# A change to a kernel

A Trainium2 kernel in raw Bass. Each change is traced through the code before it is run; then its result is given, and at the end why.

## The inputs

From the reference program:

~~~python
D_MODEL = 1024
BATCH = 1
SEQ = 256
DEPTH = 1
DEC_BATCH = 8
DEC_SEQ = 16
PAST_LEN = 128
CHUNK = 64
D_RNN = D_MODEL
N_LRU_BLOCKS = 16
LRU_BLOCK = D_RNN // N_LRU_BLOCKS
CONV_WIDTH = 4
LRU_C = 8.0
MLP_CHUNK = 128
N_MLP_GROUPS = 4
MLP_GROUP_DIM = D_MODEL // 8
D_MLP = N_MLP_GROUPS * MLP_GROUP_DIM
SPLITS = (D_RNN, 2 * D_RNN, 2 * D_RNN + D_MLP, 2 * D_RNN + 2 * D_MLP, 2 * D_RNN + 2 * D_MLP + D_MODEL)
N_IN = 2 * D_RNN + 2 * D_MLP + 2 * D_MODEL
N_EXPERTS = 32
TOP_K = 4
D_EXPERT = D_MODEL
SWIGLU_LIMIT = 7.0
SWIGLU_ALPHA = 1.702
MOE_BLOCK = 128
RMS_EPS = 1e-6
LN_EPS = 1e-5
kernel_name = "hawk_gmlp_moe_streaming_step"
_drawn_inputs = setup_inputs
def setup_inputs(seed: int = 0) -> dict:
    key = jax.random.key(seed)
    ks = iter(jax.random.split(key, 40))
    def nrm(shape, scale):
        return jax.random.normal(next(ks), shape, jnp.float32) * scale
    u_a = jax.random.uniform(next(ks), (DEPTH, D_RNN), jnp.float32, minval=0.9, maxval=0.999)
    return {
        "x_prompt": nrm((BATCH, SEQ, D_MODEL), 1.0),
        "x_sample": nrm((DEC_BATCH, DEC_SEQ, D_MODEL), 1.0),
        "state_conv": nrm((DEPTH, DEC_BATCH, CONV_WIDTH - 1, D_RNN), 1.0),
        "state_h": nrm((DEPTH, DEC_BATCH, D_RNN), 0.5),
        "norm1_g": 1.0 + nrm((DEPTH, D_MODEL), 0.02),
        "w_in": nrm((DEPTH, D_MODEL, N_IN), D_MODEL ** -0.5),
        "conv_w": nrm((DEPTH, CONV_WIDTH, D_RNN), CONV_WIDTH ** -0.5),
        "conv_b": nrm((DEPTH, D_RNN), 0.01),
        "w_rg": nrm((DEPTH, N_LRU_BLOCKS, LRU_BLOCK, LRU_BLOCK), LRU_BLOCK ** -0.5),
        "b_rg": nrm((DEPTH, D_RNN), 0.01),
        "w_ig": nrm((DEPTH, N_LRU_BLOCKS, LRU_BLOCK, LRU_BLOCK), LRU_BLOCK ** -0.5),
        "b_ig": nrm((DEPTH, D_RNN), 0.01),
        "lru_lambda": jnp.log(u_a) - jnp.log1p(-u_a),
        "ln_v_g": 1.0 + nrm((DEPTH, D_MLP), 0.02),
        "ln_v_b": nrm((DEPTH, D_MLP), 0.01),
        "w_s": nrm((DEPTH, N_MLP_GROUPS, MLP_CHUNK, MLP_CHUNK), MLP_CHUNK ** -0.5),
        "b_s": 1.0 + nrm((DEPTH, N_MLP_GROUPS, MLP_CHUNK), 0.1),
        "w_proj_a": nrm((DEPTH, D_RNN, D_MODEL), D_RNN ** -0.5),
        "w_proj_b": nrm((DEPTH, D_MLP, D_MODEL), D_MLP ** -0.5),
        "w_out": nrm((DEPTH, D_MODEL, D_MODEL), D_MODEL ** -0.5),
        "norm2_g": 1.0 + nrm((DEPTH, D_MODEL), 0.02),
        "w_router": nrm((DEPTH, D_MODEL, N_EXPERTS), D_MODEL ** -0.5),
        "b_router": nrm((DEPTH, N_EXPERTS), 0.01),
        "w_gate_up": nrm((DEPTH, N_EXPERTS, D_MODEL, 2 * D_EXPERT), D_MODEL ** -0.5),
        "b_gate_up": nrm((DEPTH, N_EXPERTS, 2 * D_EXPERT), 0.01),
        "w_down": nrm((DEPTH, N_EXPERTS, D_EXPERT, D_MODEL), D_EXPERT ** -0.5),
        "b_down": nrm((DEPTH, N_EXPERTS, D_MODEL), 0.01),
        "final_norm_g": 1.0 + nrm((D_MODEL,), 0.02),
    }
def setup_inputs(seed=0):
    import zlib
    import numpy as np
    out = dict(_drawn_inputs(seed))
    spreads = {}
    factors = {'b_rg': 23.801,
     'b_ig': 15.854,
     'ln_v_g': 2.831,
     'ln_v_b': 4.607,
     'b_gate_up': 8.0,
     'b_down': 8.0,
     'final_norm_g': 9.685}
    for name, (base, spread) in spreads.items():
        noise = np.random.default_rng([zlib.crc32(name.encode()), seed]).standard_normal(out[name].shape)
        drawn = base * np.exp(spread * noise) if base else spread * noise
        out[name] = __import__('jax').numpy.asarray(drawn.astype(out[name].dtype))
    for name, factor in factors.items():
        out[name] = (out[name] * factor).astype(out[name].dtype)
    return out
~~~

## The kernel

This version passes the check below. Parts that the changes do not touch are left out, as marked.

~~~python
from contextlib import ExitStack
import concourse.bass as bass
from concourse import mybir
ALU = mybir.AluOpType
ACT = mybir.ActivationFunctionType
F32 = mybir.dt.float32
F32R = mybir.dt.float32r
BF16 = mybir.dt.bfloat16
I32 = mybir.dt.int32
U32 = mybir.dt.uint32
AX_X = mybir.AxisListType.X
P = 128
D = 1024
CB = D // P
SEQ = 256
ST, SF = 8, 16
T = SEQ + ST * SF
TT = T // P
CW = 4
PADP = CW - 1 + SEQ
PADS = CW - 1 + SF
DM = 512
MG = DM // P
# ... lines 24 to 26 left out
RMS_EPS, LN_EPS = 1e-6, 1e-5
KB = 4
UC = 512
MIX_RING = 2
MIX_SPLIT = 3
# ... lines 32 to 36 left out
Z_U = 2
PB_U = Z_U + 2 * NZ
# ... lines 39 to 63 left out
N2_R = CONVW_R + CW * CB
ROWS = N2_R + CB
LOGIT_BANKS = (4, 5, 7)
POS_BANKS, COUNT_BANK = (4, 1, 0), 5
def hawk_gmlp_moe_streaming_step(
    nc, x_prompt, x_sample, state_conv, state_h, norm1_g, w_in, conv_w, conv_b, w_rg, b_rg, w_ig, b_ig,
# ... lines 70 to 72 left out
):
    base = (nc.sbuf_base + 31) // 32 * 32
    with ExitStack() as ctx:
        def at(name, offset, shape, dt=F32):
            return nc.alloc_sbuf_tensor_at(name, shape, dt, offset=base + offset)
        def sem(name):
            return ctx.enter_context(nc.semaphore(name))
        split_h = at("split_h", 0, [P, MIX_SPLIT, KB, UC], F32R)
        split_l = at("split_l", 24576, [P, MIX_SPLIT, KB, UC], F32R)
        raw = at("raw", 49152, [P, MIX_RING, KB, UC])
        wexp = [at(f"wexp{i}", offset, [P, 2 * D]) for i, offset in enumerate(RING_AT)]
        x_in = at("x_in", 126976, [P, TT, D])
# ... lines 85 to 87 left out
        wst = at("wst", 88064, [P, 2, MG, P])
        lng = at("lng", 92160, [P, DM])
        lnb = at("lnb", 79872, [P, DM])
        bsb = at("bsb", 71680, [P, MG, P])
        tmp = at("tmp", 94208, [P, CB // 2, T])
        state_out = at("state_out", 102400, [36, D])
        act_h = at("act_h", 102400, [P, CB, T], F32R)
        act_l = at("act_l", 114688, [P, CB, T], F32R)
        xt = at("xt", 102400, [P, CB, P])
        g1 = at("g1", 106496, [P, 2, UC])
        u1 = at("u1", 110592, [P, 2, UC])
        out_h = at("out_h", 106496, [P, D], F32R)
        out_l = at("out_l", 110592, [P, D], F32R)
        ga = at("ga", 126976, [P, CB, T])
        mrg_h = at("mrg_h", 126976, [P, CB, T], F32R)
        xc = at("xc", 139264, [P, CB, T])
        mrg_l = at("mrg_l", 139264, [P, CB, T], F32R)
# ... lines 105 to 110 stand in the diff
        gate_b = at("gate_b", 163840, [P, CB, T])
        ws_raw = at("ws_raw", 163840, [P, 2, MG, P])
        state_in = at("state_in", 172032, [32, D])
        pos_q = at("pos_q", 180224, [P, TT, NE])
        pos_o = at("pos_o", 180608, [P, TT, 1 + 3 * NE])
        iota_t = at("iota_t", 172032, [P, T])
        pick_tg = at("pick_tg", 181792, [P, T], F32R)
# ... lines 118 to 127 left out
        xpad = at("xpad", 176128, [P, CB, PADP + ST * PADS])
        yb_h = at("yb_h", 176128, [P, MG, T], F32R)
        yb_l = at("yb_l", 182272, [P, MG, T], F32R)
        bias_raw = at("bias_raw", 176128, [2 * NE, 2 * D])
        yt = at("yt", 176128, [P, CB, T])
        u = at("u", 189440, [P, MG, T])
        v = at("v", 195584, [P, TT, DM])
        y = at("y", 189440, [P, TT, D])
        lruw = at("lruw", 201728, [P, 2, CB, P])
        fnb = at("fnb", 205824, [P, D])
        rows = at("rows", 209920, [ROWS, P])
        ident = at("ident", 210432, [P, P])
        iota_s = at("iota_s", 209920, [P, P])
        cols = at("cols", 210944, [P, N2_R])
# ... lines 142 to 147 left out
        h0 = small[:, 0:64].rearrange("p (c b) -> p c b", b=ST)
        st8 = small[:, 64:128]
# ... lines 150 to 176 left out
        xn2 = at("xn2", 126976, [P, TT, D])
        squares = at("squares", 201728, [P, D])
        squares3 = at("squares3", 126976, [P, 2, UC])
        lam8 = small[:, 128:152]
        bn = small[:, 152:170].rearrange("p (t k) -> p t k", k=6)
        bnm = small[:, 170:176].rearrange("p (t k) -> p t k", k=2)
        rt = small[:, 192:256]
# ... lines 184 to 190 stand in the diff
        exp_landed = [sem(f"exp_landed{i}") for i in range(RINGS)]
# ... lines 192 to 198 stand in the diff
            sem("lam_in"), sem("lam_exp"), sem("lam_ln_in"), sem("lam_ln"), sem("lam_ready"))
        z_ready, z_evac, conv_done = sem("z_ready"), sem("z_evac"), sem("conv_done")
        gates_mm, gates_read, decay_ready, mult_in, mult_ready, lru_ready, scanned = (
            sem("gates_mm"), sem("gates_read"), sem("decay_ready"), sem("mult_in"), sem("mult_ready"),
            sem("lru_ready"), sem("scanned"))
        vmix_read = sem("vmix_read")
        v_mm, v_read, ln_in, ln_out, v_ready = sem("v_mm"), sem("v_read"), sem("ln_in"), sem("ln_out"), sem("v_ready")
        ws_turned, ws_ready, vmix_mm, yb_ready = sem("ws_turned"), sem("ws_ready"), sem("vmix_mm"), sem("yb_ready")
        pb_mm, pb_read, pa_mm, mrg_ready, wo_mm, y_ready = (
            sem("pb_mm"), sem("pb_read"), sem("pa_mm"), sem("mrg_ready"), sem("wo_mm"), sem("y_ready"))
        st_packed, st_turned, st_ready = sem("st_packed"), sem("st_turned"), sem("st_ready")
        sq2, r2_in, r2_out, xn2_ready, y_turned, yt_ready, wr_loaded, wr_ready = (
            sem("sq2"), sem("r2_in"), sem("r2_out"), sem("xn2_ready"), sem("y_turned"), sem("yt_ready"),
            sem("wr_loaded"), sem("wr_ready"))
        logits_mm, top_ready, top_exp, mask_ready, pos_mm, post_mm, gat3_ready, gtab_ready = (
            sem("logits_mm"), sem("top_ready"), sem("top_exp"), sem("mask_ready"), sem("pos_mm"),
            sem("post_mm"), sem("gat3_ready"), sem("gtab_ready"))
        quarters_mm, quarters_ready = sem("quarters_mm"), sem("quarters_ready")
        gat_ready = sem("gat_ready")
        pick_ready, pick_used, sel_ready, sel_used = (
            sem("pick_ready"), sem("pick_used"), sem("sel_ready"), sem("sel_used"))
        order_ready, table_ready, column_ready, column_seen = (
            sem("order_ready"), sem("table_ready"), sem("column_ready"), sem("column_seen"))
        gathered, xt_ready, tg_ready, pick_tg_ready, out_ready, combined, y_added, gcol_ready = (
            sem("gathered"), sem("xt_ready"), sem("tg_ready"), sem("pick_tg_ready"), sem("out_ready"), sem("combined"),
            sem("y_added"), sem("gcol_ready"))
        wexp_used, gu_mm, clipped, up_clipped, silu_done, act_ready, act_turned, act_t_high, act_t_low = (
            sem("wexp_used"), sem("gu_mm"), sem("clipped"), sem("up_clipped"), sem("silu_done"), sem("act_ready"),
            sem("act_turned"), sem("act_t_high"), sem("act_t_low"))
        out_high, gate_ready = sem("out_high"), sem("gate_ready")
        r3_mean = sem("r3_mean")
        pick_early, xt_first, gates_first = sem("pick_early"), sem("xt_first"), sem("gates_first")
        last_mm, last_high, last_low, last_combined, last_added = (
            sem("last_mm"), sem("last_high"), sem("last_low"), sem("last_combined"), sem("last_added"))
        sq3, r3_in, r3_out, out_final, stored = (
            sem("sq3"), sem("r3_in"), sem("r3_out"), [sem(f"out_final{t}") for t in range(TT)], sem("stored"))
        def halves(w):
            return w.rearrange("o (h j p) n -> (o h) p j n", j=KB, p=P)
# ... lines 237 to 254 left out
        def wait_part(eng, ready, parts, k, i, unit):
            if i < parts - 1:
                eng.wait_ge(ready, (parts - 1) * k + i + 1)
            else:
                eng.wait_ge(unit_used, unit + 1)
        samp_pad = xpad[:, :, PADP:].rearrange("p c (b j) -> p c b j", j=PADS)
        block = ctx.enter_context(nc.Block())
        @block.sync
        def _(sp):
            for t in range(2):
                sp.dma_start(x_in[:, t, :], x_prompt[:, t * P:(t + 1) * P, :].rearrange("o p d -> (o p) d")).then_inc(x_loaded[t], 16)
            sp.dma_start(x_in[:, 2, :], x_sample.rearrange("b s d -> (b s) d")).then_inc(x_loaded[2], 16)
# ... lines 267 to 280 stand in the diff
                if n in (PA_U + 1, PA_U + 3, PA_U + 5, PA_U + 7):
                    sp.wait_ge(st_packed, 2)
                    load_expert((n - PA_U - 1) // 2)
            sp.wait_ge(yb_ready, 1)
            sp.wait_ge(stored, 16)
            for t in range(2):
                sp.dma_start(y[:, t, :], x_prompt[:, t * P:(t + 1) * P, :].rearrange("o p d -> (o p) d")).then_inc(y_loaded, 16)
# ... lines 288 to 291 left out
            sp.wait_ge(low_done, MIX_U - 1)
            load_expert(6)
            sp.wait_ge(low_done, MIX_U)
            load_expert(7)
            sp.wait_ge(unit_used, MIX_U - 2)
# ... lines 297 to 303 left out
            sp.wait_ge(unit_used, MIX_U - 1)
            load_expert(10)
            load_expert(11)
            sp.wait_ge(unit_used, MIX_U)
# ... lines 308 to 337 left out
        def _(pool):
            step = [0]
            def link(ins):
                step[0] += 1
                ins.then_inc(pool_step, 1)
                pool.wait_ge(pool_step, step[0])
            link(pool.memset(ident[:], 0.0))
            pool.affine_select(out=ident[:], in_=ident[:], compare_op=ALU.not_equal, fill=1.0, base=0,
                               pattern=[[-1, P]], channel_multiplier=1).then_inc(const_ready, 1)
            pool.memset(lruw[:], 0.0).then_inc(zeroed, 1)
# ... lines 348 to 353 stand in the diff
                               w_s[:, :, 0:SF, 0:SF].rearrange("o g t s -> t (o g) s")).then_inc(ws_loaded, 16)
            for k, w in enumerate((w_rg, w_ig)):
                for q in range(2):
                    pool.dma_start(lruw[64 * q:64 * q + 64, k, :, 64 * q:64 * q + 64],
                                   w.rearrange("o (c q) i j -> q i (o c) j", q=2)[q]).then_inc(lruw_loaded, 16)
            pool.dma_start(lng[:], ln_v_g.broadcast_to([P, DM])).then_inc(ln_loaded, 16)
            pool.dma_start(lnb[:], ln_v_b.broadcast_to([P, DM])).then_inc(ln_loaded, 16)
            pool.dma_start(bsb[:], b_s.broadcast_to([P, MG, P])).then_inc(ln_loaded, 16)
# ... lines 362 to 365 left out
            for k in range(2):
                pool.wait_ge(ws_ready, k + 1)
                pool.affine_select(out=wst[:, k], in_=wst[:, k], compare_op=ALU.is_ge, fill=0.0, base=0,
                                   pattern=[[0, MG], [1, P]], channel_multiplier=-1).then_inc(const_ready, 1)
            pool.wait_ge(rows_copied, 1)
# ... lines 371 to 379 left out
            pool.affine_select(out=onehot[:], in_=onehot[:], compare_op=ALU.not_equal, fill=1.0, base=-3 * NE,
                               pattern=[[-1, NE]], channel_multiplier=1).then_inc(const_ready, 1)
            pool.dma_start(brb[:], b_router.broadcast_to([P, NE])).then_inc(late_loaded, 16)
            pool.wait_ge(gates_mm, 4)
            pool.dma_start(fnb[:], final_norm_g.rearrange("(o d) -> o d", o=1).broadcast_to([P, D])).then_inc(fnb_loaded, 16)
            pool.wait_ge(unit_used, PA_U)
# ... lines 386 to 391 left out
            pool.wait_ge(const_ready, 5)
# ... lines 393 to 395 left out
            pool.iota(gtab[:, :, :, 1], pattern=[[P, TT], [0, NE]], base=0, channel_multiplier=1,
                      allow_small_or_imprecise_dtypes=True).then_inc(const_ready, 1)
# ... lines 398 to 445 left out
                pool.nop()
            prepare(groups_on * OVER_GROUP + LAST, LAST)
        @block.scalar
        def _(act):
            def high(n):
                act.wait_ge(mix_landed[n % MIX_RING], 16 * (n // MIX_RING + 1))
                if n >= MIX_SPLIT:
# ... lines 453 to 463 stand in the diff
                act.wait_ge(xs_turned, c + 1)
                act.activation(act_h[:, c, :], ps[:, c, 0:T], ACT.Identity, scale=cols[:, G1_R + c:G1_R + c + 1]).then_inc(xn_high, 1)
            high(1)
            high(2)
            act.wait_ge(lam_in, 1)
            act.activation(st8[:, 24:32], st8[:, 16:24], ACT.Exp).then_inc(lam_exp, 1)
            act.wait_ge(lam_ln_in, 1)
            act.activation(st8[:, 40:48], st8[:, 32:40], ACT.Ln).then_inc(lam_ln, 1)
            def evacuate(c):
                for b in range(4):
                    wait_part(act, z_ready, 4, c, b, Z_U + 2 * c + 1)
                    src = ps[:, 4 * (c % 3 % 2) + b, 0:T]
                    if c < 2:
                        act.activation(xpad[:, 4 * c + b, CW - 1:PADP], src[:, 0:SEQ], ACT.Identity)
                        act.activation(samp_pad[:, 4 * c + b, :, CW - 1:],
# ... lines 479 to 483 left out
            def sigmoids(hf):
                for k, (dst, r) in enumerate(((lru_r, BRG_R), (lru_i, BIG_R))):
                    act.wait_ge(gates_mm, 2 * hf + k + 1)
                    for b in range(4):
# ... lines 488 to 491 left out
                        i_ = act.activation(dst[:, b], ps[:, bank, 0:T], ACT.Sigmoid, bias=cols[:, col:col + 1])
                    i_.then_inc(gates_read, 1)
            def decays(hf):
                act.wait_ge(lam_ready, 1)
                act.wait_ge(gates_read, 2 * hf + 1)
                for b in range(4):
                    act.activation(lru_a[:, b], lru_r[:, b], ACT.Exp, scale=st8[:, 48 + 4 * hf + b:49 + 4 * hf + b])
                for b in range(4):
                    i_ = act.activation(lru_r[:, b], lru_r[:, b], ACT.Tanh, scale=st8[:, 56 + 4 * hf + b:57 + 4 * hf + b])
                i_.then_inc(decay_ready, 1)
            def roots(hf):
                act.wait_ge(mult_in, hf + 1)
                act.activation(lru_r[:], lru_r[:], ACT.Sqrt).then_inc(mult_ready, 1)
            high(3)
            for t in range(TT):
                wait_part(act, v_mm, TT, 0, t, 1)
# ... lines 508 to 510 left out
            act.activation(st8[:, 12:15], st8[:, 8:11], ACT.Sqrt).then_inc(ln_out, 1)
            for c in range(NZ):
                if c in (6, 7):
                    roots(c - 6)
                high(Z_U + 2 * c + 3)
                evacuate(c)
                high(Z_U + 2 * c + 4)
# ... lines 518 to 522 left out
            act.preload_act_table(ACT.Sqrt)
# ... lines 524 to 534 left out
            def normalise(t):
                act.activation(xn2[:, t, :], y[:, t, :], ACT.Copy, scale=rt[:, 8 + t:9 + t]).then_inc(xn2_ready, 1)
# ... lines 537 to 544 left out
            act.activation(rt[:, 8:10], rt[:, 4:6], ACT.Sqrt).then_inc(r2_out, 1)
# ... lines 546 to 548 left out
            act.wait_ge(unit_used, MIX_U)
# ... lines 550 to 554 left out
            act.activation(rt[:, 10:11], rt[:, 6:7], ACT.Sqrt).then_inc(r2_out, 1)
# ... lines 556 to 562 left out
            def evacuate_tokens(it, halves_):
                for k in halves_:
                    act.wait_ge(gathered, it * 2 + (k + 1))
                    for c in range(4):
                        i_ = act.activation(xt[:, 4 * k + c, :], ps[:, 4 + k, c * P:(c + 1) * P], ACT.Copy, scale=n2c[:, 4 * k + c:4 * k + c + 1])
                    i_.then_inc(xt_ready, 1)
            def experts_pass(it, used, loads, last):
                for j in range(2):
                    act.wait_ge(clipped, it * 2 + (j + 1))
                    act.activation(g1[:, j], g1[:, j], ACT.Silu, scale=ALPHA).then_inc(silu_done, 1)
                if last:
                    act.preload_act_table(ACT.Sqrt)
# ... lines 575 to 581 left out
                if last:
                    for c in range(2):
                        act.wait_ge(last_mm, c + 1)
                        act.activation(out_h[:, UC * c:UC * c + UC], ps[:, 6 + c, :], ACT.Copy, scale=gate_now[:, 0:1]).then_inc(last_high, 1)
                    return
                act.wait_ge(wexp_used, used + EXP_U * loads)
                act.activation(out_h[:], ps[:, 6:8, :].rearrange("p a b -> p (a b)"), ACT.Copy, scale=gate_now[:, 0:1]).then_inc(out_high, 1)
            act.wait_ge(stored, 5 * 16)
            act.wait_ge(gathered, 2)
            for c in range(4, CB):
                i_ = act.activation(xt[:, c, :], ps[:, 3, (c - 4) * P:(c - 3) * P], ACT.Copy, scale=n2c[:, c:c + 1])
# ... lines 593 to 610 left out
            for ts in (slice(0, 2), slice(2, 3)):
                act.wait_ge(r3_in, 1 if ts.start == 0 else 2)
                act.activation(rt[:, 40 + ts.start:40 + ts.stop], rt[:, 44 + ts.start:44 + ts.stop], ACT.Sqrt).then_inc(r3_out, 1)
        @block.vector
        def _(dve):
            step = [0]
            def link(ins):
                step[0] += 1
                ins.then_inc(dve_step, 1)
                dve.wait_ge(dve_step, step[0])
            def low(n):
# ... lines 622 to 644 stand in the diff
                i_.then_inc(xn_ready, 1)
                if c == 3:
# ... lines 647 to 652 stand in the diff
            link(dve.tensor_scalar(pos_, neg, 0.0, None, ALU.max))
            dve.tensor_tensor(neg, neg, lam, ALU.min).then_inc(lam_in, 1)
            dve.wait_ge(lam_exp, 1)
            dve.tensor_scalar(one, st8[:, 24:32], 1.0, None, ALU.add).then_inc(lam_ln_in, 1)
            dve.wait_ge(lam_ln_in, 1)
            link(dve.tensor_scalar(dif, one, -1.0, None, ALU.add))
            link(dve.scalar_tensor_tensor(out=lam8[:, 16:24], in0=dif, scalar=0.0, in1=st8[:, 24:32], op0=ALU.is_equal, op1=ALU.mult))
            link(dve.tensor_scalar(dif, dif, 1e-30, None, ALU.max))
            link(dve.reciprocal(dif, dif))
            link(dve.tensor_tensor(dif, dif, st8[:, 24:32], ALU.mult))
            dve.wait_ge(lam_ln, 1)
            link(dve.tensor_tensor(dif, dif, st8[:, 40:48], ALU.mult))
            link(dve.tensor_tensor(dif, dif, lam8[:, 16:24], ALU.add))
            link(dve.tensor_tensor(dif, dif, pos_, ALU.add))
            dve.tensor_scalar(st8[:, 48:56], dif, -8.0, None, ALU.mult)
            dve.tensor_scalar(st8[:, 56:64], dif, 8.0, None, ALU.mult).then_inc(lam_ready, 1)
            def conv(k):
                for c in range(CB):
                    wk = cols[:, CONVW_R + CB * k + c:CONVW_R + CB * k + c + 1]
                    for src, dst in ((xpad[:, c, k:k + SEQ], xc[:, c, 0:SEQ]),
                                     (samp_pad[:, c, :, k:k + SF], xc[:, c, SEQ:T].rearrange("p (b s) -> p b s", s=SF))):
                        if k == 0:
                            i_ = dve.tensor_scalar(dst, src, wk, cols[:, CBIAS_R + c:CBIAS_R + c + 1], ALU.mult, ALU.add)
                        else:
                            i_ = dve.scalar_tensor_tensor(out=dst, in0=src, scalar=wk, in1=dst, op0=ALU.mult, op1=ALU.add)
                link(i_)
            def lru(hf):
                cs = slice(4 * hf, 4 * hf + 4)
                dve.wait_ge(gates_read, 2 * hf + 2)
                link(dve.tensor_tensor(lru_i[:], lru_i[:], xc[:, cs], ALU.mult))
                dve.wait_ge(decay_ready, hf + 1)
                link(dve.tensor_tensor(tmp[:], lru_a[:], lru_a[:], ALU.mult))
                link(dve.scalar_tensor_tensor(out=lru_r[:], in0=tmp[:], scalar=1.0, in1=lru_r[:], op0=ALU.add, op1=ALU.mult))
# ... lines 686 to 691 left out
                link(dve.tensor_tensor(tmp[:, :, 0:ST], first_a, h0[:, cs, :], ALU.mult))
                link(dve.tensor_tensor(first_i, first_i, tmp[:, :, 0:ST], ALU.add))
                dve.memset(first_a, 0.0)
                link(dve.memset(lru_a[:, :, 0:1], 0.0))
                link(dve.tensor_tensor_scan(xc[:, cs].rearrange("p c t -> p (c t)"), lru_a[:].rearrange("p c t -> p (c t)"),
                                            lru_i[:].rearrange("p c t -> p (c t)"), 0.0, ALU.mult, ALU.add))
                dve.tensor_copy(pack[:, cs, 27:28], xc[:, cs, SEQ - 1:SEQ])
                dve.tensor_copy(pack[:, cs, 28:36], xc[:, cs, SEQ:T].rearrange("p c (b s) -> p c b s", s=SF)[:, :, :, SF - 1]).then_inc(st_packed, 1)
                link(dve.tensor_tensor(ga[:, cs], xc[:, cs], ga[:, cs], ALU.mult))
            def lru_split(hf):
                cs = slice(4 * hf, 4 * hf + 4)
                dve.wait_ge(unit_used, PB_U)
                link(dve.tensor_copy(act_h[:, cs], ga[:, cs]))
                dve.tensor_tensor(act_l[:, cs], ga[:, cs], act_h[:, cs].bitcast(F32), ALU.subtract).then_inc(lru_ready, 1)
                dve.wait_ge(lru_ready, hf + 1)
            low(3)
# ... lines 708 to 714 left out
            link(dve.tensor_scalar(st8[:, 8:8 + TT], bnm[:, :, 1], LN_EPS, None, ALU.add))
            dve.reciprocal(st8[:, 8:8 + TT], st8[:, 8:8 + TT]).then_inc(ln_in, 1)
            low(4)
            dve.wait_ge(ln_out, 1)
            for t in range(TT):
                i_ = dve.tensor_scalar(v[:, t, :], v[:, t, :], bnm[:, t, 0:1], st8[:, 12 + t:13 + t], ALU.subtract, ALU.mult)
            link(i_)
            dve.wait_ge(ln_loaded, 48)
            link(dve.tensor_tensor(v[:], v[:], lng[:].unsqueeze(1).broadcast_to([P, TT, DM]), ALU.mult))
            dve.tensor_tensor(v[:], v[:], lnb[:].unsqueeze(1).broadcast_to([P, TT, DM]), ALU.add).then_inc(v_ready, 1)
            def gate_mix():
                for g in range(MG):
                    dve.wait_ge(vmix_mm, g + 1)
                    s_p = tmp[:, g, :]
                    dve.tensor_tensor(s_p[:, 0:SEQ].rearrange("p (n t) -> p n t", t=P), ps[:, 4 + g, 0:SEQ].rearrange("p (n t) -> p n t", t=P),
                                      bsb[:, g, :].unsqueeze(1).broadcast_to([P, 2, P]), ALU.add)
                    i_ = dve.tensor_tensor(s_p[:, SEQ:T].rearrange("p (b s) -> p b s", s=SF), ps[:, 4 + g, SEQ:T].rearrange("p (b s) -> p b s", s=SF),
                                           bsb[:, g, 0:SF].unsqueeze(1).broadcast_to([P, ST, SF]), ALU.add)
# ... lines 733 to 735 left out
            for c in range(NZ):
# ... lines 737 to 739 left out
                if c == 7:
                    link(dve.tensor_copy(yb_h[:], u[:]))
                    dve.tensor_tensor(yb_l[:], u[:], yb_h[:].bitcast(F32), ALU.subtract).then_inc(yb_ready, 1)
                    lru(1)
                low(Z_U + 2 * c + 3)
                if c == 2:
                    dve.wait_ge(z_evac, 4 + 8)
                    dve.wait_ge(const_ready, 2)
# ... lines 748 to 751 left out
                if c == 4:
# ... lines 753 to 755 left out
                    link(dve.tensor_copy(pack[:, :, 3:27].rearrange("p c (b k) -> p c b k", k=CW - 1), samp_pad[:, :, :, SF:]))
                low(Z_U + 2 * c + 4)
            lru_split(0)
            lru_split(1)
            low(PB_U + 3)
            for k in range(2):
# ... lines 762 to 765 left out
                low(PB_U + 4 + k)
            for k in range(2):
                for b in range(4):
# ... lines 769 to 775 left out
                    dve.tensor_tensor(mrg_l[:, c, :], gate_a[:, c, :], mrg_h[:, c, :].bitcast(F32), ALU.subtract).then_inc(mrg_ready, 1)
# ... lines 777 to 781 left out
            def add_mix(k, t):
                wait_part(dve, wo_mm, TT, k, t, WO_U + 2 * k + 1)
                dve.tensor_tensor(y[:, t, UC * k:UC * k + UC], y[:, t, UC * k:UC * k + UC], ps[:, 4 * (1 - k) + t, :],
                                  ALU.add).then_inc(y_ready, 1)
            def mean_square(ts, squared_parts, done):
# ... lines 787 to 790 left out
                dve.reciprocal(rt[:, 4 + n:4 + m], rt[:, 4 + n:4 + m]).then_inc(r2_in, 1)
# ... lines 792 to 809 left out
            dve.tensor_tensor(wr[:], wr[:], n2c.unsqueeze(2).broadcast_to([P, CB, NE]), ALU.mult).then_inc(wr_ready, 1)
# ... lines 811 to 826 left out
            dve.wait_ge(const_ready, 6)
# ... lines 828 to 864 left out
            dve.tensor_tensor(gat_t[2 * NE:3 * NE, :], ps[2 * NE:3 * NE, 6, 0:T], gat_t[2 * NE:3 * NE, :].bitcast(F32),
                              ALU.subtract).then_inc(gat_ready, 1)
            link(dve.scalar_tensor_tensor(out=key[:], in0=iota_s[:, 0:NE], scalar=-1.0 / 64, in1=cnt[:], op0=ALU.mult, op1=ALU.add))
# ... lines 868 to 872 left out
            link(dve.tensor_reduce(rank[:], larger[:], AX_X, ALU.add))
# ... lines 874 to 876 left out
            link(dve.tensor_reduce(order_f[:], ranked[:], AX_X, ALU.add))
            dve.tensor_copy(order_i[:], order_f[:]).then_inc(order_ready, 1)
            def over_counts():
                link(dve.memset(cap[:, 0], float(SLOTS)))
                for r, more in ((WIDE_RANK, 32), (SOLO_RANKS[0], 64), (SOLO_RANKS[1], 64), (NARROW_RANK, -32)):
                    link(dve.tensor_scalar(cap[:, 1], rank[:], float(r), float(more), ALU.is_equal, ALU.mult))
                    link(dve.tensor_tensor(cap[:, 0], cap[:, 0], cap[:, 1], ALU.add))
                for j in range(1, 3):
                    i_ = dve.tensor_scalar(cap[:, j], cap[:, 0], float(OVER_STEP * j), None, ALU.add)
                link(i_)
                for j in range(3):
                    i_ = dve.tensor_tensor(pos_o[:, :, 1 + j * NE:1 + (j + 1) * NE], pos_q[:],
                                           cap[:, j].unsqueeze(1).broadcast_to([P, TT, NE]), ALU.subtract)
# ... lines 890 to 893 left out
                link(dve.tensor_tensor_scan(over_v[:], over_v[:], flat_found, 0.0, ALU.mult, ALU.add))
# ... lines 895 to 897 left out
                link(dve.tensor_reduce(group_n[:], groups[:], AX_X, ALU.add))
                dve.tensor_copy(cnt_i[:], group_n[:])
                link(dve.tensor_tensor(flat_found, flat_found, over_v[:], ALU.mult))
            def over_tables(row):
                    flat_found = found[:].rearrange("p j e -> p (j e)")
                    for dst, idx in ((over_q, iota_s[0:1, 1:3 * NE + 1].unsqueeze(1).broadcast_to([1, OVER_ROWS, 3 * NE])),
# ... lines 904 to 908 left out
                        link(dve.tensor_reduce(over_f[0:1, row:row + OVER_ROWS], over_eq[:], AX_X, ALU.add))
# ... lines 910 to 914 left out
            def add_to_tokens(it, t):
                dve.wait_ge(combined, it * TT + (t + 1))
                b = COMBINE_BANKS[t]
                dve.tensor_tensor(y[:, t, :], y[:, t, :], ps[:, b:b + 2, :].rearrange("p a b -> p (a b)"), ALU.add).then_inc(y_added, 1)
            def experts_pass(it, used, loads, split, table_row=None):
# ... lines 920 to 923 left out
                for j in range(2):
# ... lines 925 to 932 left out
                    dve.scalar_tensor_tensor(out=u1[:, j], in0=u1[:, j], scalar=1.0, in1=g1[:, j],
                                             op0=ALU.add, op1=ALU.mult).then_inc(act_ready, 1)
# ... lines 935 to 939 left out
                if not split:
                    dve.wait_ge(gate_ready, it + 1)
                    for c in range(2):
                        dve.wait_ge(last_high, c + 1)
                        dve.scalar_tensor_tensor(out=out_l[:, UC * c:UC * c + UC], in0=ps[:, 6 + c, :], scalar=gate_now[:, 0:1],
                                                 in1=out_h[:, UC * c:UC * c + UC].bitcast(F32), op0=ALU.mult, op1=ALU.subtract).then_inc(last_low, 1)
# ... lines 946 to 949 left out
                dve.scalar_tensor_tensor(out=out_l[:], in0=ps[:, 6:8, :].rearrange("p a b -> p (a b)"), scalar=gate_now[:, 0:1],
                                         in1=out_h[:].bitcast(F32), op0=ALU.mult, op1=ALU.subtract).then_inc(out_ready, 1)
# ... lines 952 to 965 left out
            for n in range(2 * TT):
                c, t = n // TT, n % TT
                dve.wait_ge(last_combined, n + 1)
                dve.tensor_tensor(y[:, t, UC * c:UC * c + UC], y[:, t, UC * c:UC * c + UC], ps[:, 2 * t + c, :], ALU.add).then_inc(last_added, 1)
            for ts in (slice(0, 2), slice(2, 3)):
                n, m = ts.start, ts.stop
                dve.wait_ge(sq3, TT + m)
                link(dve.tensor_tensor(rt[:, 44 + n:44 + m], rt[:, 32 + n:32 + m], rt[:, 32 + TT + n:32 + TT + m], ALU.add))
                link(dve.tensor_scalar(rt[:, 44 + n:44 + m], rt[:, 44 + n:44 + m], 1.0 / D, RMS_EPS, ALU.mult, ALU.add))
                dve.reciprocal(rt[:, 44 + n:44 + m], rt[:, 44 + n:44 + m]).then_inc(r3_in, 1)
            dve.wait_ge(fnb_loaded, 16)
            for t, roots in ((0, 1), (1, 1), (2, 2)):
                dve.wait_ge(r3_out, roots)
                dve.scalar_tensor_tensor(out=y[:, t, :], in0=y[:, t, :], scalar=rt[:, 40 + t:41 + t], in1=fnb[:],
                                         op0=ALU.mult, op1=ALU.mult).then_inc(out_final[t], 1)
        @block.tensor
        def _(pe):
            def three(out, a_h, a_l, b_h, b_l, start, stop):
                pe.matmul(out, a_h, b_h, start=start, stop=False)
# ... lines 985 to 1010 stand in the diff
                    if before:
                        before(b)
                    for j in range(KB):
                        cols_ = slice(b * P, (b + 1) * P)
                        i_ = three(ps[:, bank + b, 0:T], split_h[:, slot, j, cols_], split_l[:, slot, j, cols_],
                                   x_h[:, k_blocks + j, :], x_l[:, k_blocks + j, :], start and j == 0, stop and j == KB - 1)
                    if b == 3:
                        i_.then_inc(unit_used, 1)
# ... lines 1019 to 1035 stand in the diff
                    channel_unit((Z_U + 2 * c_in_group + h) % MIX_SPLIT, KB * h, 4 * (c_in_group % 2), (act_h, act_l), h == 0, h == 1,
                                 z_ready if h else None, bank_wait if h == 0 else None)
# ... lines 1038 to 1046 stand in the diff
                    if hf == 0:
                        pe.wait_ge(z_evac, 4 * (6 + k))
                    elif k == 0:
                        pe.wait_ge(vmix_read, 1)
                    else:
                        pe.wait_ge(z_evac, 4 * 8)
                    for b in range(4):
                        i_ = pe.matmul(ps[:, 4 * (1 - k) + b, 0:T], lruw[:, k, 4 * hf + b, :], xc[:, 4 * hf + b, :], start=True, stop=True)
                    i_.then_inc(gates_mm, 1)
            pe.wait_ge(conv_done, 1)
            pe.wait_ge(lruw_loaded, 64)
            lru_gates(0)
            pe.wait_ge(v_ready, 1)
            pe.wait_ge(const_ready, 4)
            pe.wait_ge(gates_read, 1)
            for g in range(MG):
                for t in range(TT):
                    i_ = pe.matmul(ps[:, 4 + g, t * P:(t + 1) * P], v[:, t, g * P:(g + 1) * P], wst[:, t // 2, g, :], start=True, stop=True)
                i_.then_inc(vmix_mm, 1)
            z_chunk(6, 0, 12 + Z_U, lambda b: pe.wait_ge(gates_read, 2))
            lru_gates(1)
            z_chunk(7, 1, 14 + Z_U, lambda b: pe.wait_ge(gates_read, 3))
            z_chunk(8, 2, 16 + Z_U, lambda b: pe.wait_ge(gates_read, 4))
            pe.wait_ge(yb_ready, 1)
            for k in range(2):
                pe.wait_ge(low_done, PB_U + k + 1)
                pe.wait_ge(z_evac, 4 * (9 + k))
                channel_unit((PB_U + k) % MIX_SPLIT, 0, 4 * (1 - k), (yb_h, yb_l), True, True, pb_mm)
            for k in range(2):
                for h in range(2):
                    n = PA_U + 2 * k + h
                    pe.wait_ge(lru_ready, h + 1)
                    pe.wait_ge(low_done, n + 1)
                    channel_unit(n % MIX_SPLIT, KB * h, 4 * (1 - k), (act_h, act_l), h == 0, h == 1, pa_mm if h else None,
                                 (lambda b: pe.wait_ge(pb_read, 4 * k + b + 1)) if h == 0 else None)
            def mix_tokens(k, h, t, js=range(KB)):
                n = WO_U + 2 * k + h
                pe.wait_ge(low_done, n + 1)
                pe.wait_ge(mrg_ready, 4 * (h + 1))
                for j in js:
                    ts_ = slice(t * P, (t + 1) * P)
                    i_ = three(ps[:, 4 * (1 - k) + t, :], mrg_h[:, KB * h + j, ts_], mrg_l[:, KB * h + j, ts_],
                               split_h[:, n % MIX_SPLIT, j, :], split_l[:, n % MIX_SPLIT, j, :],
                               h == 0 and j == 0, h == 1 and j == KB - 1)
                if js[-1] == KB - 1:
                    if t == TT - 1:
                        i_.then_inc(unit_used, 1)
                    elif h:
                        i_.then_inc(wo_mm, 1)
            def turn_tokens(k, t):
# ... lines 1097 to 1099 left out
                for c in range(4):
                    i_ = pe.transpose(ps[:, 4 + t, c * P:(c + 1) * P], y[:, t, UC * k + c * P:UC * k + (c + 1) * P], ident[:])
# ... lines 1102 to 1110 left out
            for c in range(CB):
                i_ = pe.transpose(ps[0:36, 4 * (c // 4) + 3, (c % 4) * P:(c % 4 + 1) * P], pack[:, c, :], ident[:])
# ... lines 1113 to 1132 left out
            pe.wait_ge(const_ready, 5)
# ... lines 1134 to 1144 left out
            def first_tokens(t, cs):
# ... lines 1146 to 1150 left out
                for c in cs:
# ... lines 1152 to 1158 left out
            pe.wait_ge(const_ready, 6)
# ... lines 1160 to 1323 left out
~~~

## The check

Each version is built for the chip and then run in the instruction-level simulator with its race detector on. The run must end, and the outputs must be finite and agree with the reference within bounds. A version can fail by a data race, a semaphore race, a deadlock, NaN or inf, wrong values, a read of memory that it has not written, or a refusal by the build. The simulator fills memory that was never written with NaN and refuses most reads of bytes that still belong to an earlier tile.

## Change 1, to the kernel above

~~~diff
--- before.py
+++ after.py
@@ -105,6 +105,7 @@
         act_t = at("act_t", 176128, [P, CB, P])
         gate_a = at("gate_a", 151552, [P, CB, T])
         xs = at("xs", 151552, [P, TT, D])
+        scale = at("scale", 139264, [P, TT, P])
         bias_hl = at("bias_hl", 114688, [2 * NE, 2 * D], F32R)
         bdn = at("bdn", 184320, [3 * NE, D])
         bdn_hl = at("bdn_hl", 122880, [3 * NE, D], F32R)
@@ -184,7 +185,7 @@
         n2c = small[:, 256:264]
         ps = ctx.enter_context(nc.psum_tensor("ps", [P, 8, 512], F32))
         x_loaded, rows_loaded = [sem(f"x_loaded{t}") for t in range(TT)], sem("rows_loaded")
-        lruw_loaded, ws_loaded, ln_loaded = sem("lruw_loaded"), sem("ws_loaded"), sem("ln_loaded")
+        state_loaded, lruw_loaded, ws_loaded, ln_loaded = sem("state_loaded"), sem("lruw_loaded"), sem("ws_loaded"), sem("ln_loaded")
         late_loaded, y_loaded, bias_loaded = sem("late_loaded"), sem("y_loaded"), sem("bias_loaded")
         fnb_loaded = sem("fnb_loaded")
         mix_landed = [sem(f"mix_landed{i}") for i in range(MIX_RING)]
@@ -192,7 +193,8 @@
         high_done, low_done, unit_used = sem("high_done"), sem("low_done"), sem("unit_used")
         const_ready, pool_step, dve_step = sem("const_ready"), sem("pool_step"), sem("dve_step")
         zeroed = sem("zeroed")
-        squared, rstd_in, rstd_out, xs_ready = sem("squared"), sem("rstd_in"), sem("rstd_out"), sem("xs_ready")
+        squared, rstd_in, rstd_out, scale_ready = sem("squared"), sem("rstd_in"), sem("rstd_out"), sem("scale_ready")
+        state_turned, state_copied, low_first = sem("state_turned"), sem("state_copied"), sem("low_first")
         rows_turned, rows_copied, xs_turned, xn_high, xn_ready = (
             sem("rows_turned"), sem("rows_copied"), sem("xs_turned"), sem("xn_high"), sem("xn_ready"))
         lam_in, lam_exp, lam_ln_in, lam_ln, lam_ready = (
@@ -267,14 +269,15 @@
             for r, a in ((G1_R, norm1_g), (CBIAS_R, conv_b), (BRG_R, b_rg), (BIG_R, b_ig), (LAM_R, lru_lambda), (N2_R, norm2_g)):
                 sp.dma_start(rows[r:r + CB, :], a.rearrange("o (c p) -> (o c) p", p=P)).then_inc(rows_loaded, 16)
             sp.dma_start(rows[CONVW_R:N2_R, :], conv_w.rearrange("o k (c p) -> (o k c) p", p=P)).then_inc(rows_loaded, 16)
-            sp.dma_start(state_in[0:24, :], state_conv.rearrange("o b k d -> (o b k) d")).then_inc(rows_loaded, 16)
-            sp.dma_start(state_in[24:32, :], state_h.rearrange("o b d -> (o b) d")).then_inc(rows_loaded, 16)
             def load_expert(n):
                 sp.dma_start(exp_slot(n), exp_unit(n % 2, n // 2)).then_inc(exp_landed[n], 16)
             for n in range(MIX_U):
                 if n >= MIX_RING:
                     sp.wait_ge(low_done, n - MIX_RING + 1)
                 sp.dma_start(raw[:, n % MIX_RING], mix_unit(n)).then_inc(mix_landed[n % MIX_RING], 16)
+                if n == 0:
+                    sp.dma_start(state_in[0:24, :], state_conv.rearrange("o b k d -> (o b k) d")).then_inc(state_loaded, 16)
+                    sp.dma_start(state_in[24:32, :], state_h.rearrange("o b d -> (o b) d")).then_inc(state_loaded, 16)
                 if n == PA_U:
                     sp.wait_ge(v_ready, 1)
                     sp.dma_start(new_v_sample.rearrange("o b s d -> (o b s) d"), v[:, 2, :]).then_inc(stored, 16)
@@ -348,6 +351,7 @@
             pool.memset(ws_raw[:, 1], 0.0).then_inc(zeroed, 1)
             pool.memset(xpad[:, :, 0:CW - 1], 0.0).then_inc(const_ready, 1)
             pool.wait_ge(zeroed, 2)
+            pool.wait_ge(mix_landed[0], 16)
             pool.dma_start(ws_raw[:, 0], w_s.rearrange("o g t s -> t (o g) s")).then_inc(ws_loaded, 16)
             for b in range(ST):
                 pool.dma_start(ws_raw[b * SF:(b + 1) * SF, 1, :, b * SF:(b + 1) * SF],
@@ -453,11 +457,18 @@
                     act.wait_ge(unit_used, n - MIX_SPLIT + 1)
                 act.activation(split_h[:, n % MIX_SPLIT], raw[:, n % MIX_RING], ACT.Copy).then_inc(high_done, 1)
             act.preload_act_table(ACT.Sqrt)
-            for t in range(TT):
+            def square_input(t):
                 act.wait_ge(x_loaded[t], 16)
                 act.activation(xs[:, t, :], x_in[:, t, :], ACT.Square, accum_out=st8[:, t:t + 1]).then_inc(squared, 1)
-            act.wait_ge(rstd_in, 1)
-            act.activation(st8[:, 8:8 + TT], st8[:, 4:4 + TT], ACT.Sqrt).then_inc(rstd_out, 1)
+            def root_input(t):
+                act.wait_ge(rstd_in, t + 1)
+                act.activation(st8[:, 8 + t:9 + t], st8[:, 4 + t:5 + t], ACT.Sqrt).then_inc(rstd_out, 1)
+            square_input(0)
+            square_input(1)
+            root_input(0)
+            square_input(2)
+            root_input(1)
+            root_input(2)
             high(0)
             act.wait_ge(rows_copied, 1)
             for c in range(CB):
@@ -622,23 +633,26 @@
                 dve.wait_ge(high_done, n + 1)
                 dve.tensor_tensor(split_l[:, n % MIX_SPLIT], raw[:, n % MIX_RING],
                                   split_h[:, n % MIX_SPLIT].bitcast(F32), ALU.subtract).then_inc(low_done, 1)
-            dve.wait_ge(squared, TT)
-            link(dve.tensor_scalar(st8[:, 4:4 + TT], st8[:, 0:TT], 1.0 / D, RMS_EPS, ALU.mult, ALU.add))
-            dve.reciprocal(st8[:, 4:4 + TT], st8[:, 4:4 + TT]).then_inc(rstd_in, 1)
-            dve.wait_ge(rstd_out, 1)
+            def token_scale(t):
+                dve.wait_ge(rstd_out, t + 1)
+                dve.tensor_scalar(scale[:, t, :], ident[:], st8[:, 8 + t:9 + t], None, ALU.mult).then_inc(scale_ready, 1)
+            dve.wait_ge(const_ready, 1)
             for t in range(TT):
-                dve.tensor_scalar(xs[:, t, :], x_in[:, t, :], st8[:, 8 + t:9 + t], None, ALU.mult).then_inc(xs_ready, 1)
-            dve.wait_ge(rows_turned, 1)
-            link(dve.tensor_copy(cols[:], ps[:, 0, 0:N2_R]))
-            dve.tensor_copy(n2c, ps[:, 0, N2_R:ROWS])
-            turned = ps[:, 1, 0:CB * 32].rearrange("p (c r) -> p c r", r=32)
-            dve.tensor_copy(samp_pad[:, :, :, 0:CW - 1], turned[:, :, 0:24].rearrange("p c (b k) -> p c b k", k=CW - 1))
-            dve.tensor_copy(h0, turned[:, :, 24:32]).then_inc(rows_copied, 1)
-            low(0)
-            for k in range(2):
-                dve.wait_ge(ws_turned, k + 1)
-                dve.tensor_copy(wst[:, k].rearrange("p g t -> p (g t)"), ps[:, 6 + k, :]).then_inc(ws_ready, 1)
+                dve.wait_ge(squared, t + 1)
+                link(dve.tensor_scalar(st8[:, 4 + t:5 + t], st8[:, t:t + 1], 1.0 / D, RMS_EPS, ALU.mult, ALU.add))
+                dve.reciprocal(st8[:, 4 + t:5 + t], st8[:, 4 + t:5 + t]).then_inc(rstd_in, 1)
+                token_scale(t)
+                if t == 1:
+                    dve.wait_ge(rows_turned, 1)
+                    link(dve.tensor_copy(cols[:], ps[:, 7, T:T + N2_R]))
+                    dve.tensor_copy(n2c, ps[:, 7, T + N2_R:T + ROWS]).then_inc(rows_copied, 1)
+            def low_part(j):
+                dve.wait_ge(high_done, 1)
+                dve.tensor_tensor(split_l[:, 0, j], raw[:, 0, j], split_h[:, 0, j].bitcast(F32),
+                                  ALU.subtract).then_inc(low_first if j < KB - 1 else low_done, 1)
             for c in range(CB):
+                for j in {0: (0,), 3: (1, 2), 4: (3,)}.get(c, ()):
+                    low_part(j)
                 dve.wait_ge(xn_high, c + 1)
                 i_ = dve.scalar_tensor_tensor(out=act_l[:, c, :], in0=ps[:, c, 0:T], scalar=cols[:, G1_R + c:G1_R + c + 1],
                                               in1=act_h[:, c, :].bitcast(F32), op0=ALU.mult, op1=ALU.subtract)
@@ -647,6 +661,13 @@
                     dve.wait_ge(xn_ready, 4)
                     dve.nop().then_inc(z_evac, 4)
             low(1)
+            dve.wait_ge(state_turned, 1)
+            turned = ps[:, 3, 0:CB * 32].rearrange("p (c r) -> p c r", r=32)
+            dve.tensor_copy(samp_pad[:, :, :, 0:CW - 1], turned[:, :, 0:24].rearrange("p c (b k) -> p c b k", k=CW - 1))
+            dve.tensor_copy(h0, turned[:, :, 24:32]).then_inc(state_copied, 1)
+            for k in range(2):
+                dve.wait_ge(ws_turned, k + 1)
+                dve.tensor_copy(wst[:, k].rearrange("p g t -> p (g t)"), ps[:, 6 + k, :]).then_inc(ws_ready, 1)
             low(2)
             lam, neg, pos_, one, dif = cols[:, LAM_R:LAM_R + CB], st8[:, 16:24], lam8[:, 0:8], st8[:, 32:40], lam8[:, 8:16]
             link(dve.tensor_scalar(neg, lam, -1.0, None, ALU.mult))
@@ -985,26 +1006,20 @@
                 pe.matmul(out, a_h, b_l, start=False, stop=False)
                 return pe.matmul(out, a_l, b_h, start=False, stop=stop)
             pe.wait_ge(const_ready, 1)
-            pe.wait_ge(rows_loaded, 9 * 16)
-            pe.transpose(ps[:, 0, 0:ROWS], rows[:], ident[0:ROWS, 0:ROWS])
-            for c in range(CB):
-                i_ = pe.transpose(ps[:, 1, 32 * c:32 * c + 32], state_in[:, c * P:(c + 1) * P], ident[0:32, 0:32])
-            i_.then_inc(rows_turned, 1)
-            for c in range(CB):
-                if c == 0:
-                    pe.wait_ge(rows_copied, 1)
-                    pe.wait_ge(xs_ready, TT)
-                if c == 4:
-                    pe.wait_ge(ws_loaded, 16 * (1 + ST))
-                    for k in range(2):
-                        for g in range(MG):
-                            i_ = pe.transpose(ps[:, 6 + k, g * P:(g + 1) * P], ws_raw[:, k, g, :], ident[:])
-                        i_.then_inc(ws_turned, 1)
-                if c == 6:
-                    pe.wait_ge(ws_ready, 2)
-                for t in range(TT):
-                    i_ = pe.transpose(ps[:, c, t * P:(t + 1) * P], xs[:, t, c * P:(c + 1) * P], ident[:])
-                i_.then_inc(xs_turned, 1)
+            def turn_input(t, cs):
+                pe.wait_ge(scale_ready, t + 1)
+                for c in cs:
+                    i_ = pe.matmul(ps[:, c, t * P:(t + 1) * P], x_in[:, t, c * P:(c + 1) * P], scale[:, t, :], start=True, stop=True)
+                    if t == TT - 1:
+                        i_.then_inc(xs_turned, 1)
+            turn_input(0, range(0, 7))
+            pe.wait_ge(rows_loaded, 7 * 16)
+            pe.transpose(ps[:, 7, T:T + ROWS], rows[:], ident[0:ROWS, 0:ROWS]).then_inc(rows_turned, 1)
+            turn_input(1, range(0, 7))
+            pe.wait_ge(rows_copied, 1)
+            turn_input(0, range(7, 8))
+            turn_input(1, range(7, 8))
+            turn_input(2, range(0, 8))
             def channel_unit(slot, k_blocks, bank, act_hl, start, stop, ready=None, before=None):
                 x_h, x_l = act_hl
                 for b in range(4):
@@ -1019,17 +1034,36 @@
                     elif ready:
                         i_.then_inc(ready, 1)
             for h in range(2):
-                pe.wait_ge(xn_ready, 4 * (h + 1))
-                pe.wait_ge(low_done, h + 1)
-                for t in range(TT):
-                    for j in range(KB):
-                        ts_ = slice(t * P, (t + 1) * P)
-                        i_ = three(ps[:, t, :], act_h[:, KB * h + j, ts_], act_l[:, KB * h + j, ts_],
-                                   split_h[:, h, j, :], split_l[:, h, j, :], h == 0 and j == 0, h == 1 and j == KB - 1)
-                    if t == TT - 1:
-                        i_.then_inc(unit_used, 1)
-                    elif h:
-                        i_.then_inc(v_mm, 1)
+                if h == 1:
+                    pe.wait_ge(xn_ready, CB)
+                    pe.wait_ge(state_loaded, 32)
+                    for c in range(CB):
+                        i_ = pe.transpose(ps[:, 3, 32 * c:32 * c + 32], state_in[:, c * P:(c + 1) * P], ident[0:32, 0:32])
+                    i_.then_inc(state_turned, 1)
+                    pe.wait_ge(ws_loaded, 16 * (1 + ST))
+                    for k in range(2):
+                        for g in range(MG):
+                            i_ = pe.transpose(ps[:, 6 + k, g * P:(g + 1) * P], ws_raw[:, k, g, :], ident[:])
+                        i_.then_inc(ws_turned, 1)
+                    pe.wait_ge(low_done, 2)
+                for j in range(KB):
+                    if h == 0:
+                        if j < KB - 1:
+                            pe.wait_ge(low_first, j + 1)
+                        else:
+                            pe.wait_ge(low_done, 1)
+                    if h == 0 or j == 0:
+                        for t in range(TT):
+                            if h == 0:
+                                pe.wait_ge(xn_ready, max(j, t) + 1)
+                            for jj in (range(j, j + 1) if h == 0 else range(KB)):
+                                ts_ = slice(t * P, (t + 1) * P)
+                                i_ = three(ps[:, t, :], act_h[:, KB * h + jj, ts_], act_l[:, KB * h + jj, ts_],
+                                           split_h[:, h, jj, :], split_l[:, h, jj, :], h == 0 and jj == 0, h == 1 and jj == KB - 1)
+                            if t == TT - 1 and (h == 1 or j == KB - 1):
+                                i_.then_inc(unit_used, 1)
+                            elif h:
+                                i_.then_inc(v_mm, 1)
             def z_chunk(c, c_in_group, low_needed, bank_wait):
                 for h in range(2):
                     pe.wait_ge(low_done, low_needed + (h + 1))
@@ -1038,9 +1072,11 @@
             with pe.Fori(0, 2) as g:
                 def first_free(b):
                     pe.wait_ge(v_read, min(b + 1, TT))
+                    if b == 3:
+                        pe.wait_ge(state_copied, 1)
                     pe.wait_ge(z_evac, g * 12 + (b + 1))
                 z_chunk(0, 0, g * 6 + Z_U, first_free)
-                z_chunk(1, 1, g * 6 + (Z_U + 2), None)
+                z_chunk(1, 1, g * 6 + (Z_U + 2), lambda b: pe.wait_ge(ws_ready, max(b - 1, 1)))
                 z_chunk(2, 2, g * 6 + (Z_U + 4), lambda b: pe.wait_ge(z_evac, g * 12 + (b + 5)))
             def lru_gates(hf):
                 for k in range(2):
~~~

### Trace

1. Hunks in order.
- `scale` is added at 139264, `[P, TT, P]` F32, 1536 bytes per partition.
- Semaphores: `xs_ready` becomes `scale_ready`; `state_loaded`, `state_turned`, `state_copied` and `low_first` are new.
- Sync: the two `state_in` loads move after `mix_unit(0)` and count on `state_loaded`.
- Pool: `pool.wait_ge(mix_landed[0], 16)` precedes the `ws_raw` loads.
- Scalar: squares and roots go token tile by token tile.
- Vector: a diagonal `scale` per tile replaces the scaling of `xs`; `cols` and `n2c` come from bank 7; `low(0)` becomes four `low_part`s; the state and `wst` copies follow `low(1)`.
- Tensor: matmuls against `scale` replace the transposes of `xs`; state and `ws` transposes move between h = 0 and h = 1; h = 0 runs j outermost; z chunks 0 and 1 gain waits.

2. Does `scale` share bytes with live data? It covers 139264 to 140800. `x_in` covers 126976 to 139264, so they only touch. `xc` and `mrg_l` share its start. `xc` is first written by `conv`, which sits behind `dve.wait_ge(z_evac, 4 + 8)`. Eight of those increments need z results, hence PE work issued after the last `turn_input`, and the skill's TensorE page says matmuls complete in program order. `ga`, over `x_in`, is likewise filled from z banks after those matmuls. `xs` at 151552 is now only the squares' discarded output. The address lines 118 to 127 are left out and are not guessed at.

3. Does the tile loop stall? ACT does squares 0 and 1, then root 0 on `rstd_in` 1. DVE at t = 0 needs `squared` 1, links, raises `rstd_in` to 1, waits for `rstd_out` 1 and raises `scale_ready` to 1. At t = 1 it needs `squared` 2, raises `rstd_in` to 2, and waits for root 1, which follows only square 2 on ACT. `scale_ready` reaches 2, then DVE waits for `rows_turned`. PE gets there with `scale_ready` 1 and `rows_loaded` 7 × 16. The tuple list has six entries and `conv_w` is the seventh, so 112 is exact. At t = 2 the chain ends with root 2. `root_input(t)` uses only st8 columns 4+t and 8+t, so tiles do not touch. No cycle exists.

4. Is the new matmul correct and legal? The stationary operand is `x_in[:, t, c*P:(c+1)*P]` (token by feature) and the moving one is `scale[:, t, :]`. `lhsT.T @ rhs` gives feature by token, each column times its token's factor. Both are F32 from SBUF at partition 0, the output is 128 columns in one bank, and F32 matmuls already exist (`lruw` with `xc`). `ident` is waited for by `dve.wait_ge(const_ready, 1)`; Pool's first `const_ready` increment is on its `affine_select`. `x_in` is ordered through `x_loaded`, `squared`, `scale_ready`. Each matmul has start=True; clearing the bank's bits leaves earlier tiles' data alone, as the skill's PSUM page states, and nothing accumulates there.

5. Rows in bank 7: N2_R is 72 if the five eight-row groups and 32 conv rows fill it, and ROWS is then 80. Columns 384 to 464 fit in 512. Can PE collide with DVE's copy out of bank 7? While DVE copies, PE runs `turn_input(1, range(0, 7))`, banks 0 to 6. It touches bank 7 only after `pe.wait_ge(rows_copied, 1)`, which is on the `n2c` copy, after the linked `cols` copy. ACT's use of `cols` also waits for `rows_copied`. Closed.

6. What else relied on `rows_copied`? Pool's later wait guards `iota_s` over `rows`. The transpose has read `rows` by then. That signal no longer covers `state_in`. `iota_t` and `gate_b` overlap `state_in`; `gate_b` is live through the merge stage, long after `state_turned`. The exact Pool lines 371 to 379 are left out.

7. `xs_turned` rises only for t = 2, c = 0 to 7. Tiles 0 and 1 of column 7 are issued before that loop. When it reaches c + 1, all 384 columns of bank c are complete. ACT reads bank c, then DVE reads it after `xn_high` c + 1, while ACT is on another bank.

8. Does h = 0 overwrite a bank too early? At j = 0 the waits are `xn_ready` 1, 2, 3 for t = 0, 1, 2: each bank t has been read by both engines. For j = 3 the wait is 4, which covers `act_h` and `act_l` block 3. `low_part(0)` precedes c = 0, parts 1 and 2 precede c = 3, part 3 precedes c = 4. PE at j = 1 needs `low_first` 2, which DVE gives without needing PE's h = 0 work. ACT's `high(0)` stands before its `rows_copied` wait, so `high_done` 1 arrives. No deadlock. `raw[:, 0]` is refilled after `low_done` 1, the last part.

9. Accumulation and counts: start holds only for h = 0, jj = 0, and stop for h = 1, jj = 3; groups for t sit in separate banks 0, 1, 2, so a start cannot clear another group's bits. The transposes between use banks 3, 6 and 7. `unit_used` rises at h = 0, j = 3, t = 2 and at h = 1, t = 2, giving 2. `v_mm` rises for h = 1, t = 0 and 1, matching `wait_part(act, v_mm, TT, 0, t, 1)`.

10. State and `ws` transposes: PE first waits for `xn_ready` 8, so banks 3, 6 and 7 have been read by both engines. `state_loaded` 32 is the full count of two DMAs. `ws_loaded` depends on Pool, which depends only on `mix_landed[0]`; the next load on that semaphore follows `low_done` 1, so 16 means unit 0 landed. DVE's `low(1)` comes before its `state_turned` wait, so PE's `low_done` 2 is served. State columns end at 256.

11. Are those banks freed before z? Chunk 0 uses banks 0 to 3. Bank 3 now waits for `state_copied`, which is on `h0`, after the `samp_pad` copy on the same in-order engine. Chunk 1 uses banks 4 to 7: `max(b - 1, 1)` gives 1, 1, 1, 2, so bank 6 needs `ws_ready` 1 and bank 7 needs 2. In trip g = 1, `first_free` reaches `z_evac` 16, which is the 4 from the nop plus chunks 0 to 2; banks 4 to 7 are free, as without the change.

12. Do `samp_pad` and `h0` have their readers ordered? ACT writes only columns from CW-1 on, disjoint from the state columns. `conv` and `lru` are on DVE after many linked instructions following the copy. `wst` goes to Pool through `ws_ready` as before.

13. Weighing: every new wait has a producer that does not depend on it, and each reused bank or buffer has a closing wait. The riskiest new access is the state transposes in bank 3 between act reads and z chunk 0; `pe.wait_ge(xn_ready, CB)` and `pe.wait_ge(state_copied, 1)` close it. The residual risk lies in left-out lines that might have leaned on `rows_copied`. The forecast is a pass.

Verdict before the run: it passes the check (chance of passing: 88 in 100).

### Result

The version passed the check. It also gave the right result on a Trainium2 chip.

## Why change 1 passed

A near version failed with a data race:

~~~text
PsumBankConflict: PSUM bank conflict (core 0): PE WRITE(ps) and the earlier Activation READ(ps) both use PSUM bank 1, partitions 0-31, and nothing orders them: the earlier instruction is Activation instruction #9 and engine PE is only synchronized with Activation instructions through #8.
Prior Instruction I-5122 : ACT Activation wait:S[xs_turned]>=2 out=[dt.float32r@act_h_78_set+384:[[3072, 128], [1, 384]]] in=[dt.float32@ps_set+512:[[4096, 128], [1, 384]], 0, dt.float32@cols_126_set+1:[[72, 128], [1, 1]], 0] func=ActivationFunctionType.Identity  update:S[xn_high]++1
[cut]
~~~

From that version to this one:

~~~diff
--- before.py
+++ after.py
@@ -647,9 +647,11 @@
                     link(dve.tensor_copy(cols[:], ps[:, 7, T:T + N2_R]))
                     dve.tensor_copy(n2c, ps[:, 7, T + N2_R:T + ROWS]).then_inc(rows_copied, 1)
+            def low_part(j):
+                dve.wait_ge(high_done, 1)
+                dve.tensor_tensor(split_l[:, 0, j], raw[:, 0, j], split_h[:, 0, j].bitcast(F32),
+                                  ALU.subtract).then_inc(low_first if j < KB - 1 else low_done, 1)
             for c in range(CB):
-                if c < KB:
-                    dve.wait_ge(high_done, 1)
-                    dve.tensor_tensor(split_l[:, 0, c], raw[:, 0, c], split_h[:, 0, c].bitcast(F32),
-                                      ALU.subtract).then_inc(low_first if c < KB - 1 else low_done, 1)
+                for j in {0: (0,), 3: (1, 2), 4: (3,)}.get(c, ()):
+                    low_part(j)
                 dve.wait_ge(xn_high, c + 1)
                 i_ = dve.scalar_tensor_tensor(out=act_l[:, c, :], in0=ps[:, c, 0:T], scalar=cols[:, G1_R + c:G1_R + c + 1],
@@ -1047,5 +1049,4 @@
                 for j in range(KB):
                     if h == 0:
-                        pe.wait_ge(xn_ready, j + 1)
                         if j < KB - 1:
                             pe.wait_ge(low_first, j + 1)
@@ -1054,4 +1055,6 @@
                     if h == 0 or j == 0:
                         for t in range(TT):
+                            if h == 0:
+                                pe.wait_ge(xn_ready, max(j, t) + 1)
                             for jj in (range(j, j + 1) if h == 0 else range(KB)):
                                 ts_ = slice(t * P, (t + 1) * P)
~~~

The weakest place is h = 0 with `j` outermost. Already at `j` = 0 the loop `for t in range(TT)` writes `ps[:, t, :]`, banks 0, 1 and 2, which still hold the turned input for `c` = 0, 1, 2. ACT reads each bank into `act_h`, DVE then into `act_l`; `xn_ready` reaches `c + 1` only after both.

The line that keeps it right is `pe.wait_ge(xn_ready, max(j, t) + 1)`: 1, 2, 3 at `j` = 0, and 4 at `j` = 3. It covers both the operand block `j` and the bank `t`.

The near version waited once per `j`, `pe.wait_ge(xn_ready, j + 1)`, which covers the operand only. At `j` = 0, `t` = 1 that is a count of 1. The message fits: the ACT read at `ps_set+512` is bank 1, it waits for `xs_turned` 2, writes `act_h` block 1 and raises `xn_high`, and PE is synchronized one Activation instruction short. The PE side is not printed; it is likely the `j` = 0, `t` = 1 matmul.

The deciding rule is the message's, and the skill's PSUM page agrees: two engines on one bank and quadrant at once collide. The near version on a chip: not run. This version gave the right result there.

The trace in hindsight. The forecast was right. Step 8 decided it: it ran `j` = 0 and found waits of "1, 2, 3 for t = 0, 1, 2", so each bank has been read by both engines before PE writes it. The recounts hold: `scale` ends at 140800, N2_R is 72 (the message's `cols` row length agrees), and `z_evac` 16 is 4 plus three chunks of 4. Step 13 named bank 3 as the riskiest access, while the near version broke in bank 1, which step 8 had closed. Steps 2 and 6 leaned on left-out lines, the other addresses and Pool's code; the pass shows no fault there, including what once leaned on `rows_copied`.

To carry over. When a matmul loop is reordered so that the contraction index is outermost, check that the wait before each write covers the last reader of that output bank, as well as the operand block; here that takes the larger of the two indices.
